# A change to a kernel

A Trainium2 kernel in Tile. Each change is traced through the code before it is run; then its result is given, and at the end why.

## The inputs

From the reference program:

~~~python
D_MODEL = 1024
BATCH = 1
SEQ = 256
DEPTH = 2
GRID_W = 64
CTX_LEN = 256
EPS = 1e-6
D_MIX = D_MODEL
W_POOL = D_MIX // 4
W_CONV = D_MIX // 4
W_NA = D_MIX // 4
W_SSD = D_MIX - W_POOL - W_CONV - W_NA
POOL_WINDOWS = (2, 4, 8, 16)
POOL_GROUP = W_POOL // len(POOL_WINDOWS)
CONV_K = 3
NA_HEADS = 4
NA_HEAD_DIM = W_NA // NA_HEADS
WIN_R = 8
WIN_C = 16
COL_BLOCK = 16
COL_BAND = 32
SSD_HEAD_DIM = 64
SSD_HEADS = W_SSD // SSD_HEAD_DIM
SSD_GROUPS = 2
SSD_STATE = 128
SSD_CONV_K = 3
SSD_CHUNK = 128
SSD_XBC = W_SSD + 2 * SSD_GROUPS * SSD_STATE
D_IN_PROJ = W_POOL + 3 * W_CONV + 3 * W_NA + W_SSD + SSD_XBC + 2 * SSD_HEADS
PROJ_SPLITS = (W_POOL, W_POOL + 3 * W_CONV, W_POOL + 3 * W_CONV + 3 * W_NA)
D_FF = 2816
N_EXPERTS = 8
TOP_K = 2
D_FF_EXPERT = 1408
kernel_name = 'hybrid_pool_conv_na_ssd_moe_dit'
~~~

The reference program's inputs, by name, type and shape:

~~~text
x: float32 [1, 256, 1024]
c: float32 [1, 1024]
ctx: float32 [1, 256, 1024]
c_ctx: float32 [1024]
w_ada: float32 [2, 1024, 6144]
b_ada: float32 [2, 6144]
g_mix: float32 [2, 1024]
g_ffn: float32 [2, 1024]
w_in: float32 [2, 1024, 2824]
w_out: float32 [2, 1024, 1024]
pool_w: float32 [2, 4, 64, 64]
pool_scale: float32 [2, 256]
conv_w: float32 [2, 3, 256]
na_rpb: float32 [2, 4, 15, 31]
ssd_conv_w: float32 [2, 3, 768]
ssd_conv_b: float32 [2, 768]
ssd_dt_bias: float32 [2, 2, 4]
ssd_a_log: float32 [2, 2, 4]
ssd_d: float32 [2, 4]
ssd_norm_g: float32 [2, 256]
ffn_w_gu: float32 [1, 1024, 5632]
ffn_w_down: float32 [1, 2816, 1024]
moe_router: float32 [1, 1024, 8]
moe_w_gu: float32 [1, 8, 1024, 2816]
moe_w_down: float32 [1, 8, 1408, 1024]
g_final: float32 [1024]
~~~

## The kernel

This version passes the check below. Parts that the changes do not touch are left out, as marked.

~~~python
from contextlib import ExitStack, contextmanager
import numpy as np
import concourse.bass as bass
import concourse.tile as tile
from concourse import mybir
F32 = mybir.dt.float32
F32R = mybir.dt.float32r
I32 = mybir.dt.int32
AF = mybir.ActivationFunctionType
OP = mybir.AluOpType
AX = mybir.AxisListType
P = 128
T = 512
NEG = -1.0e30
EPS = 1e-6
NEXP = 8
TCARGS = dict(schedule_with_timeline_sim=True)
NRAW = 5
NRAWA = (0, 2)
NRAWF = 10
PSB = dict(g=4, s=2, m=2)
TMPB = dict(t2=6, sd=4, sh=4, at=4)
NEARLY = 264
NSPLIT = 3
DFF = 2816
DFE = 1408
KORD = (4, 5, 6, 7, 0, 1, 2, 3)
OSLOT = ("xst", "Bt", "nab", "zs", None, None, "BT", "CT")
ADAFILL = (0, 1, 0, 1, 0, 1, 0, 1, 0, 1, 0, 1, 0, 1, 0, 1, 0, 0, 1, 1, 0, 0, 0, 2, 0, 0, 0, 0, 0, 0, 0, 0, 0, 0, 0, 0, 0, 0, 0, 0, 1, 1, 1, 0, 0, 1, 0, 0, 0, 1, 0, 0, 0, 1, 0, 0, 0, 0, 0, 0, 0, 2)
NATT = ((4, 4, 4, 4, 4, 4, 4, 4, 4, 4, 4, 4, 4, 4, 4, 4), (2, 2, 2, 2, 2, 2, 2, 2, 2, 2, 2, 2, 2, 2, 2, 2))
ATAGS = 'mmm'
G4 = 'gggg'
# ... lines 33 to 45 stand in the diff
DPS = 'sm'
ADAPIN = ((1,), (0, 1), (0, 1))
TASKS = {1: (0, 4), 6: (1,), 7: (2,), 8: (3,)}
CUTS = (1, 2)
LATER = 6
AHEAD = 16
MCOL = dict(z0=1792, z1=1920, q0=1024, q1=1152, k0=1280, k1=1408, xs0=2048, xs1=2176, B0=2304, B1=2432, C0=2560, C1=2688,
            pool0=0, pool1=128, h0=256, h1=384, bg0=512, bg1=640, cg0=768, cg1=896)
MFIRST = ("xs0", "xs1", "B0", "B1")
MORDER = (('C0', 'C1', 'z0', 'z1', 'q0', 'q1', 'k0', 'k1', 'h0', 'pool1', 'pool0', 'cg0', 'bg0', 'h1', 'cg1', 'bg1'), ('C0', 'C1', 'z1', 'z0', 'q1', 'k0', 'q0', 'k1', 'pool1', 'pool0', 'h0', 'cg0', 'bg0', 'h1', 'cg1', 'bg1'))
CONST = {}
def _const_pack():
    cols = []
    pos = 0
    def add(name, a):
        nonlocal pos
        a = np.asarray(a, np.float32).reshape(P, -1)
        CONST[name] = (pos, a.shape[1])
        pos += a.shape[1]
        cols.append(a)
    i = np.arange(P)
    add("sel", (i[:, None] % 32 == np.arange(8)[None, :]))
    add("ones", np.ones((P, P)))
    add("ident", np.eye(P))
    add("up", (i[:, None] <= i[None, :]))
    add("low", (i[:, None] >= i[None, :]))
    add("ups", (i[:, None] < i[None, :]))
    add("iota", np.broadcast_to(i[None, :], (P, P)))
    add("iota8", np.broadcast_to(np.arange(8)[None, :], (P, 8)))
    t = np.arange(256)
    inv = np.zeros((P, 2, 256), np.float32)
    for g, win in enumerate((2, 4, 8, 16)):
        lo = np.clip(t - win // 2, 0, 256)
        hi = np.clip(t - win // 2 + win, 0, 256)
        inv[(g % 2) * 64:(g % 2) * 64 + 64, g // 2, :] = (np.float32(1.0) / (hi - lo).astype(np.float32))[None]
    add("inv", inv)
    add("negf", np.where(i[:, None] <= i[None, :], 0.0, NEG))
    add("negr", np.where(i[:, None] >= i[None, :], 0.0, NEG))
    return np.concatenate(cols, axis=1).astype(np.float32)
CONST_ARR = np.ascontiguousarray(_const_pack())
SH_F = [("cvec", 16), ("bada", 96), ("gmix", 16), ("gffn", 16), ("gfin", 8), ("router", 64)]
LY_F = [("poolw", 256), ("pscale", 2), ("convw", 6), ("sconvw", 18), ("sconvb", 6), ("dtb", 8), ("alog", 8),
        ("ssdd", 256), ("ssdg", 256)]
# ... lines 89 to 105 left out
def pack_inputs(inp):
# ... lines 107 to 110 left out
    xx = np.concatenate([g["x"][0], g["ctx"][0]], axis=0)
# ... lines 112 to 117 left out
    put(sh, SH, "cvec", np.stack([feat(g["c"][0]), feat(g["c_ctx"])], axis=2))
    put(sh, SH, "bada", np.concatenate([feat(g["b_ada"][l]) for l in range(2)], axis=1))
    put(sh, SH, "gmix", np.concatenate([feat(g["g_mix"][l]) for l in range(2)], axis=1))
    put(sh, SH, "gffn", np.concatenate([feat(g["g_ffn"][l]) for l in range(2)], axis=1))
# ... lines 122 to 125 left out
    for l in range(2):
# ... lines 127 to 132 left out
        put(ly[l], LY, "convw", np.stack([feat(g["conv_w"][l, i]) for i in range(3)], axis=2))
        put(ly[l], LY, "sconvw", np.stack([feat(g["ssd_conv_w"][l, i]) for i in range(3)], axis=2))
# ... lines 135 to 152 left out
    for nt, ch in enumerate(ADA):
# ... lines 154 to 157 left out
    for i, n in enumerate(MFIRST):
        first[:, :, :, :, i, :] = wi[:, :, :, MCOL[n]:MCOL[n] + P].reshape(2, 4, 2, P, P).transpose(0, 1, 3, 2, 4)
    out["wi0"] = first.reshape(2, 4, P, 1024)
    vd = np.concatenate([wi[..., 1536:1792], wi[..., 2816:2824]], axis=3)
    out["wi1"] = np.ascontiguousarray(vd.reshape(2, 2, 4, P, 264).transpose(0, 1, 3, 2, 4)).reshape(2, 2, P, 1056)
    rest = np.empty((2, 16, P, 8, P), np.float32)
    for l in range(2):
        for i, n in enumerate(MORDER[l]):
# ... lines 166 to 183 left out
    out["fd"] = np.ascontiguousarray(np.concatenate(blocks, axis=0)).reshape(22, P, 1024)
# ... lines 185 to 191 left out
class Piece:
    def __init__(self, col, n, expert, whole):
        self.col, self.row, self.n, self.expert, self.whole = col, col % P, n, expert, whole
class Kern:
    def __init__(self, tc, a, dbg=None, stop=None):
        self.tc, self.nc, self.a, self.dbg = tc, tc.nc, a, dbg
        nc = self.nc
        self.V, self.A, self.G, self.E = nc.vector, nc.scalar, nc.gpsimd, nc.tensor
# ... lines 200 to 202 left out
        self.rank, self.nsel, self.flushaft, self.adaaft, self.mgu = None, 0, None, None, None
        self.adatag, self.lead, self.alead = "s", None, None
    def weights(self, ap, n=1024):
        return self.split(self.raw(ap, n, split=True), n)
    def split(self, r, n=1024):
        wh = self.splitp.tile([P, 1056], F32R, name="wh")
        wl = self.splitp.tile([P, 1056], F32R, name="wl")
        cuts = CUTS[self.ahead is not None]
        cut = n // cuts
        for i in range(cuts):
            h, lo = (t[:, i * cut:i * cut + cut] for t in (wh, wl))
# ... lines 214 to 225 left out
        return wh, wl
    def raw(self, ap, n=1024, parts=1, pool=None, split=False):
# ... lines 228 to 250 left out
        r = pool.tile([P, 1056], F32, name="raw")
# ... lines 252 to 269 left out
    def mm(self, out, l, r, start=True, stop=True):
        return self.E.matmul(out, l, r, start=start, stop=stop, skip_group_check=True)
# ... lines 272 to 287 left out
        return self.psum.tile([P, 512], F32, tag=tag, name=name, bufs=PSB[tag])
# ... lines 289 to 292 left out
    def small(self, n, name="sm", dt=F32):
        return self.smp.tile([P, n], dt, tag="sm%d" % n, name=name)
    def rsqrt(self, ms, n):
        V = self.V
        ti = self.small(n, "rsi", I32)
# ... lines 298 to 300 left out
        V.tensor_scalar(ti, ms.bitcast(I32), 1, None, op0=OP.logical_shift_right)
        if n == 2:
            V.tensor_scalar(mh, ms, -0.5, None, op0=OP.mult)
        V.tensor_scalar(y.bitcast(I32), ti, -1.0, float(0x5F3759DF), op0=OP.mult, op1=OP.add)
        for _ in range(3):
# ... lines 306 to 314 left out
    def hilo(self, pair, sl, src):
        self.A.activation(pair[:, 0, sl], src, AF.Copy)
        return self.V.tensor_tensor(pair[:, 1, sl], src, pair[:, 0, sl].bitcast(F32), op=OP.subtract)
# ... lines 318 to 325 left out
        self.V.tensor_scalar(chv, cv, 0.5, None, op0=OP.mult)
# ... lines 327 to 351 left out
    def ada_end(self, l, group, ev):
        n = len(group)
        o = self.ps(self.adatag, "adao")
        for q in range(4):
            m = self.mm(o[:, 2 * n * q:2 * n * q + 2 * n], ev[:, q * P:q * P + P], self.cst("sel")[:, 0:2 * n])
# ... lines 357 to 359 left out
        for i, nt in enumerate(group):
            self.ada_out(l, nt, o[:, 0:8 * n].rearrange("p (q i j) -> p q i j", i=n, j=2)[:, :, i])
    def ada_out(self, l, nt, ov):
# ... lines 363 to 365 left out
        for q0 in (0, 2):
            c0 = ch[q0]
            o = self.V.tensor_tensor(m[:, q0:q0 + 2, :], ov[:, q0:q0 + 2, :],
# ... lines 369 to 408 left out
    def rbcast(self, r, nt, after=None):
# ... lines 410 to 430 left out
    def normed(self, l, c0, rb, name):
        H, first, last = [], [], []
        for k in range(8):
# ... lines 434 to 436 left out
            fs, ls = [], []
            sl = [slice(j * 256, j * 256 + 256) for j in range(2)]
            for j, s in enumerate(sl):
                fs.append(self.V.scalar_tensor_tensor(h[:, s], self.x[:, k, s], ga[:, j:j + 1], rb[:, s],
                                                      op0=OP.mult, op1=OP.mult))
                hi = self.A.activation(H[k][:, 0, s], h[:, s], AF.Identity, bias=sh[:, j:j + 1])
            for j, s in enumerate(sl):
                ls.append(self.V.scalar_tensor_tensor(H[k][:, 1, s], h[:, s], sh[:, j:j + 1],
                                                      H[k][:, 0, s].bitcast(F32), op0=OP.add, op1=OP.subtract))
            first.append(fs)
            last.append(ls)
            if k == 0:
                self.inorder(fs)
                self.lead, self.alead = fs[-1], hi
            else:
                self.inorder(last[k - 2][-1:] * (k > 1) + fs + last[k - 1])
            yield H
    def three(self, out, w, c0, X, sl, start, stop):
        wh, wl = w
        s = slice(c0, c0 + P)
        first = self.mm(out, wh[:, s], X[:, 0, sl], start=start, stop=False)
        self.mm(out, wl[:, s], X[:, 0, sl], start=False, stop=False)
        self.mm(out, wh[:, s], X[:, 1, sl], start=False, stop=stop)
        return first
    def group4(self, src, X, sls, korder=range(8), w0=None):
        pst = [self.ps(t, "g4") for t in G4]
        for b in range(4):
            w = self.weights(src[b]) if b or not w0 else w0
            for kk in range(2):
                k = 2 * b + kk
                for m in range(4):
                    sl = sls[m]
                    n = sl.stop - sl.start
                    self.three(pst[m][:, :n], w, (kk * 4 + m) * P, X[korder[k]], sl, k == 0, k == 7)
        return pst
    def tile1(self, src, X, sl):
        p = self.ps("g", "g1")
        w = self.weights(src)
        n = sl.stop - sl.start
        for k in range(8):
            self.three(p[:, :n], w, k * P, X[k], sl, k == 0, k == 7)
        return p
    def setup(self, es):
        tc, nc = self.tc, self.nc
        self.persist = es.enter_context(tc.tile_pool(name="persist", bufs=1))
        self.smp = es.enter_context(tc.tile_pool(name="small", bufs=4))
        self.psum = es.enter_context(tc.tile_pool(name="psum", bufs=4, space=bass.MemoryType.PSUM))
        self.accp = es.enter_context(tc.tile_pool(name="accp", bufs=1))
        self.adap = es.enter_context(tc.tile_pool(name="adap", bufs=1))
        self.rawp = es.enter_context(tc.tile_pool(name="rawp", bufs=NRAW))
        self.splitp = es.enter_context(tc.tile_pool(name="splitp", bufs=NSPLIT))
# ... lines 488 to 506 left out
        V = self.V
# ... lines 508 to 522 left out
    def evac_conv(self, name, ps, n):
# ... lines 524 to 531 left out
        else:
            y = self.cy.rearrange("p s t -> p (s t)")
            self.V.tensor_tensor(y, ps[:, :n * 256], y, op=OP.mult)
            self.hilo(self.out(2 + c), slice(0, n * 256), y)
    def evac_pool(self, name, ps, n):
        i = int(name[-1])
        V = self.V
# ... lines 539 to 558 left out
        for h in range(2):
            r = slice(64 * h, 64 * h + 64)
# ... lines 561 to 570 left out
    def vdt(self, l, H):
        pst = [self.ps(t, "vps") for t in VT]
        for b in range(2):
            wh, wl = self.weights(self.a["wi1"][l, b], 1056)
            for kk in range(4):
                k = 4 * b + kk
                s = slice(kk * 264, kk * 264 + 264)
                for t in range(4):
                    ts = slice(t * P, t * P + P)
                    p = pst[t][:, 0:264]
                    self.mm(p, H[k][:, 0, ts], wh[:, s], start=k == 0, stop=False)
                    self.mm(p, H[k][:, 0, ts], wl[:, s], start=False, stop=False)
                    self.mm(p, H[k][:, 1, ts], wh[:, s], start=False, stop=k == 7)
# ... lines 584 to 592 left out
        self.V.scalar_tensor_tensor(zh, th, 1.0, zh, op0=OP.add, op1=OP.mult)
# ... lines 594 to 599 left out
    def attn(self, full):
        V, A = self.V, self.A
        def scores(ctx, c, qt):
# ... lines 603 to 606 left out
            for i in range(2):
                r = slice(64 * i, 64 * i + 64)
# ... lines 609 to 612 left out
        def stage1(ctx, h, qt, S):
# ... lines 614 to 618 left out
            if ctx:
                V.tensor_reduce(nm, S[:, :nk], axis=AX.X, op=OP.max, negate=True)
                A.activation(pr, S[:, :nk], AF.Exp, bias=nm, accum_out=sm)
            else:
# ... lines 623 to 625 left out
                V.tensor_reduce(nm, sb, axis=AX.X, op=OP.max, negate=True)
# ... lines 627 to 643 left out
        live = []
# ... lines 645 to 652 left out
        def pv(ctx, c):
# ... lines 654 to 664 left out
            self.hilo(self.out(4 + c), slice(o0, o0 + 256), op[:, :256])
# ... lines 666 to 685 left out
    def ssd(self, full):
        V, A, G = self.V, self.A, self.G
# ... lines 688 to 695 left out
        V.tensor_tensor(ab, ab, x, op=OP.max)
# ... lines 697 to 701 left out
        V.tensor_scalar(s, u, 2.0, None, op0=OP.add)
        V.reciprocal(s, s)
        V.tensor_tensor(s, s, u, op=OP.mult)
        q = sm(32, "dtq")
        V.tensor_tensor(q, s, s, op=OP.mult)
# ... lines 707 to 710 left out
        V.scalar_tensor_tensor(pl, pl, 1.0, s, op0=OP.add, op1=OP.mult)
        V.tensor_scalar(x, x, 0.0, None, op0=OP.max)
        dt = sm(32, "dt")
        V.scalar_tensor_tensor(dt, pl, 2.0, x, op0=OP.mult, op1=OP.add)
# ... lines 715 to 731 left out
        V.tensor_tensor(cs, cs, dt, op=OP.mult)
# ... lines 733 to 739 left out
        self.hilo(la2, slice(0, 32), la)
# ... lines 741 to 743 left out
        st = {}
# ... lines 745 to 781 left out
        def decay(c, d):
# ... lines 783 to 786 left out
            for h in range(4):
                s = slice(h * P, h * P + P)
# ... lines 789 to 792 left out
            for h in range(4):
                s = slice(h * P, h * P + P)
# ... lines 795 to 797 left out
        for c in (2, 3, 0, 1) if full else (0, 1):
            ts = slice(c * P, c * P + P)
# ... lines 800 to 805 left out
            gp = self.ps("s", "gram")
            for g in range(2):
                self.mm(gp[:, g * P:g * P + P], self.BT[:, g, ts], self.CT[:, g, ts])
            gm = self.tmp("gram", "sh")[:, :256]
            A.copy(gm, gp[:, :256])
# ... lines 811 to 829 left out
            for d in ds:
                for h in range(4):
                    s = slice(h * 64, h * 64 + 64)
# ... lines 833 to 843 left out
        for f in range(2):
# ... lines 845 to 847 left out
            self.hilo(self.out(6 + f), slice(0, nt * P), p[:, :nt * P])
    def mixer_first(self, l, acc, pre=None, fill=None):
        al = slice(0, T)
# ... lines 851 to 875 left out
    def slot(self, tag, n=None):
# ... lines 877 to 884 left out
    def mixer(self, l, full, first, fill):
# ... lines 886 to 888 left out
        V, A = self.V, self.A
        n = 2 if full else 1
        self.slots, self.O, self.n = {}, {}, n
# ... lines 892 to 900 left out
        al, la = slice(0, T), slice(0, 256 * n)
        for i, name in enumerate(MFIRST):
            self.evac_xbc(name, pst[i], 2)
        self.vdt(l, H)
        units, todo, ssd, attn = iter(()), set(MORDER[l]), True, True
        for i, name in enumerate(MORDER[l]):
# ... lines 907 to 919 left out
            todo.discard(name)
            if ssd and not todo & {"C0", "C1", "z0", "z1"}:
                ssd = self.ssd(full)
            if attn and not todo & {"q0", "q1", "k0", "k1"}:
                attn, units = None, self.attn(full)
            for _ in range(NATT[l][i]):
                next(units, None)
            fill()
        for _ in units:
# ... lines 929 to 947 left out
    def resid(self, l, c0, d, ps, n, acc=None):
        gt = self.modt[l, c0 + d]
        for j in range(n):
            s = slice(j * 256, j * 256 + 256)
            self.V.scalar_tensor_tensor(self.x[:, d, s], ps[:, s], gt[:, j:j + 1], self.x[:, d, s],
# ... lines 953 to 955 left out
    def ffn(self, l, acc, fill):
        self.adatag = FADA
        V, A = self.V, self.A
# ... lines 959 to 963 left out
        al = slice(0, T)
# ... lines 965 to 976 left out
        for gi, n in enumerate(FGROUPS):
# ... lines 978 to 1009 left out
    def route_chunk(self, k):
# ... lines 1011 to 1013 left out
        if k % 4 == 0:
            self.htr = [self.ps("sg"[k // 4], "httr") for _ in range(2)]
# ... lines 1016 to 1024 left out
    def moe_route(self, fill):
        V, A, E = self.V, self.A, self.E
        mp = self.moep
        self.ht = mp.tile([P, 2, 2, 1024], F32R, name="ht", bufs=1)
# ... lines 1029 to 1031 left out
        for n, shape, tag, bufs in late:
# ... lines 1033 to 1037 left out
        ones, ups = (mp.tile([P, P], F32R, name="r" + c, bufs=1) for c in ("ones", "ups"))
# ... lines 1039 to 1043 left out
        def s16(name):
            t = mp.tile([P, 16], F32, name=name, bufs=1)
            return t, t.rearrange("p (t e) -> p t e", t=2)
        def s64(name):
            t = mp.tile([P, 128], F32, tag="sorting", name=name, bufs=1)
            return t[:, 0:64].rearrange("p (i e) -> p i e", i=8), t.rearrange("p (t i e) -> p t i e", t=2, i=8)
        def s8(name):
            return mp.tile([P, 8], F32, name=name, bufs=1)
# ... lines 1052 to 1059 left out
        for j in range(2):
            mxv = mp.tile([P, 2], F32, name="topv%d" % j, bufs=1)
            turn.append(V.tensor_reduce(mxv, Lv, axis=AX.X, op=OP.max))
# ... lines 1063 to 1065 left out
            ix = mp.tile([P, 2], F32, name="topi%d" % j, bufs=1)
            turn.append(V.tensor_reduce(ix, eqv, axis=AX.X, op=OP.min))
# ... lines 1068 to 1073 left out
        mk = mp.tile([P, 16], F32R, name="emask", bufs=1)
        turn.append(V.tensor_tensor(mk, masks[0][0], masks[1][0], op=OP.add))
        self.flushaft = turn[-1]
        rp = self.ps("m", "rank")
# ... lines 1078 to 1094 left out
        q, _ = s64("longer")
        turn.append(V.tensor_tensor(q, key[:, None, :].to_broadcast([P, 8, 8]),
                                    key[:, :, None].to_broadcast([P, 8, 8]), op=OP.is_gt))
        sel, ops = self.select(0, rk)
        turn.append(ops.pop(0))
        pos = s8("lpos")
        turn.append(V.tensor_reduce(pos, q, axis=AX.X, op=OP.add))
        turn.append(ops.pop(0))
        oh = mp.tile([P, 64], F32, name="order", bufs=1)
# ... lines 1104 to 1106 left out
        def by_order(src, name):
            _, q = s64(name)
# ... lines 1109 to 1111 left out
            return x, xv, [a, V.tensor_reduce(xv, q, axis=AX.X, op=OP.add)]
        self.rank, rsv, ops = by_order(rkv, "ranks")
        turn += ops
        turn += self.select(0, self.rank, sel, 1)[1]
        for hh, t in LOORD[0]:
            parts(hh, t)
        q, _ = s64("oheid")
        turn.append(V.tensor_tensor(q, ohv, io8[:, None, :].to_broadcast([P, 8, 8]), op=OP.mult))
        eid = s8("eid")
        turn.append(V.tensor_reduce(eid, q, axis=AX.X, op=OP.add))
        eidi = mp.tile([P, 8], I32, name="eidi", bufs=1)
        turn.append(V.tensor_copy(eidi, eid))
        for hh, t in LOORD[1]:
            parts(hh, t)
        self.xslots = self.xslots + [self.early]
        self.eid = {0: 0}
        for i in range(1, 8):
            self.eid[i] = self.nc.values_load(eidi[0:1, i:i + 1], engines=[mybir.EngineType.SP], min_val=1, max_val=7)
        self.inorder(turn)
        sel = self.select_flat(0, sel)
        self.parts = {0: self.pieces(0)}
        self.moe_gather(self.parts[0], sel, True)
        self.ada_flush()
        e2 = mp.tile([P, 2], F32, name="ge2", bufs=1)
        V.tensor_tensor(e2, vals[1], vals[0], op=OP.subtract)
        A.activation(e2, e2, AF.Exp)
        g1 = mp.tile([P, 2], F32, name="gg1", bufs=1)
        V.tensor_scalar(g1, e2, 1.0, None, op0=OP.add)
        V.reciprocal(g1, g1)
        V.tensor_tensor(e2, e2, g1, op=OP.mult)
        gate, gv = s16("gate")
        t1, t1v = s16("gtmp")
        V.tensor_tensor(gv, masks[0][1], g1[:, :, None].to_broadcast([P, 2, 8]), op=OP.mult)
        V.tensor_tensor(t1v, masks[1][1], e2[:, :, None].to_broadcast([P, 2, 8]), op=OP.mult)
        V.tensor_tensor(gate, gate, t1, op=OP.add)
        self.gate, gsv, _ = by_order(gv, "gates")
        self.back = {0: self.moe_back(0, sel, 1)}
        self.dump("d_gate", gate)
        self.dump("d_rank", rk)
        cnt = s8("lcnt")
        V.tensor_copy(cnt, rp[:, 0:8])
        yield
        cap = s8("slots")
        for i in range(8):
            if i == 0 or CAPS[i] != CAPS[i - 1]:
                self.G.memset(cap[:, i:8], float(CAPS[i]))
        ov = s8("over")
        q, _ = s64("lens")
        self.inorder([self.glu, V.tensor_tensor(q, ohv, cnt[:, None, :].to_broadcast([P, 8, 8]), op=OP.mult)])
        V.tensor_reduce(ov, q, axis=AX.X, op=OP.add)
# ... lines 1162 to 1172 stand in the diff
            V.tensor_reduce(at, ky, axis=AX.X, op=OP.min)
            V.tensor_scalar(at, at, 64.0, None, op0=OP.add)
            oj = self.small(8, "ovo")
            V.tensor_scalar(oj, io8, at, None, op0=OP.is_equal)
            V.tensor_tensor(oj, oj, ov, op=OP.mult)
            V.tensor_tensor(ov, ov, oj, op=OP.subtract)
            ky = self.small(8, "ove")
            V.tensor_tensor(ky, eid, oj, op=OP.mult)
            V.tensor_reduce(nv[:, j:j + 1], ky, axis=AX.X, op=OP.add)
            for src, dst in ((restv, self.orank), (gsv, self.ogate)):
                pk = self.small(16, "ovp")
# ... lines 1184 to 1190 stand in the diff
        return src[:, t * 8 + i:t * 8 + i + 1]
    def select(self, g, rank, sel=None, n0=0):
        n = len(GROUPS[g])
        first = sel is None
        if first:
            self.nsel += 1
            if self.nsel % 2:
                sel = self.accp.tile([P, 2, 2, P], F32R, tag="acc", name="sel")
            else:
# ... lines 1200 to 1212 stand in the diff
        return sel, ops
    def select_flat(self, g, sel):
        return [sel[:, t, :len(GROUPS[g])].rearrange("p e s -> p (e s)") for t in range(2)]
    def one_hot(self, out, place, skip=0):
        return self.V.tensor_scalar(out, self.cst("iota")[:, :out.shape[-1]], float(skip + 1), place, op0=OP.add,
                                    op1=OP.is_equal)
    def select_back(self, sel, gates):
        n = len(gates)
        selT = self.moep.tile([P, 2, 256], F32R, name="selT", bufs=2)
        gs = self.moep.tile([P, 2], F32, name="gslot", bufs=2)
        gp = self.ps("m", "gsps")
        p = self.ps("m", "seltr")
# ... lines 1225 to 1234 stand in the diff
        return selT, gs
# ... lines 1236 to 1252 stand in the diff
        for ps in pieces:
            if ps[0].whole:
                t = self.moep.tile([P, 1, 8, P], F32, name="xgw" if last else "xgv", bufs=1)
            for c in ps:
                if not c.whole:
                    c.x = self.moep.tile([P, 2, 8, P], F32R, tag="xg", name="xg", bufs=2)[:, :, :, :c.n]
                else:
                    c.x = t[:, :, :, c.row:c.row + c.n]
        m = None
        for kp in range(4):
            p = self.ps("s", "gath")
            for i in range(2):
                k = 2 * kp + i
                for j, (q, t) in enumerate((q, t) for q in range(2) for t in range(2)):
                    prev, m = m, self.mm(p[:, i * n:i * n + n], self.ht[:, q, t, k * P:k * P + P], sel[t],
                                         start=j == 0, stop=j == 3)
                    if prev is not None:
                        self.inorder([prev, m])
                    elif self.mgu is not None:
                        self.inorder([self.mgu, m])
            pv = p[:, :2 * n].rearrange("p (k s) -> p k s", k=2)
            for c in sorted((c for ps in pieces for c in ps), key=lambda c: c.whole):
                src = pv[:, :, c.col:c.col + c.n]
                if c.whole:
                    sh = self.modt[1, 24 + 2 * kp, 2][:, :, 0:1].to_broadcast([P, 2, c.n])
                    self.V.tensor_tensor(c.x[:, 0, 2 * kp:2 * kp + 2], src, sh, op=OP.add)
                    continue
                for i in range(2):
                    k = 2 * kp + i
                    sh = self.modt[1, 24 + k][:, 0:1]
                    self.A.activation(c.x[:, 0, k], src[:, i], AF.Identity, bias=sh)
                    self.V.scalar_tensor_tensor(c.x[:, 1, k], src[:, i], sh, c.x[:, 0, k].bitcast(F32),
                                                op0=OP.add, op1=OP.subtract)
    def expert(self, eids, passes, ys, last=False):
        V, A, E = self.V, self.A, self.E
        mp, a = self.moep, self.a
        whole, split = set(), set()
        for pieces, _ in passes:
            if pieces[0].whole:
                w = mp.tile([P, 1, 11, P], F32, name="aTw" if last else "aTv", bufs=1)
            for c in pieces:
                (whole if c.whole else split).add(c.expert)
                if c.whole:
                    c.a = w[:, :, :, c.row:c.row + c.n]
                else:
                    c.a = mp.tile([P, 2, 11, P], F32R, name="aT", bufs=1)
        def trans(pieces, h, j, n):
            p = self.ps("m", "atr")
            for i in range(n):
                E.transpose(p[:, i * P:i * P + P], h[:, i * P:i * P + P], self.cst("ident"))
            src = p[:, :n * P].rearrange("p (f s) -> p f s", f=n)
            if pieces[0].whole:
                A.copy(w[:, 0, 2 * j:2 * j + n], src)
                return
            a, = (c.a for c in pieces)
            A.copy(a[:, 0, 2 * j:2 * j + n], src)
            V.tensor_tensor(a[:, 1, 2 * j:2 * j + n], src, a[:, 0, 2 * j:2 * j + n].bitcast(F32), op=OP.subtract)
        def blocks(gu, *at):
            ws = {}
            for e in eids:
                if gu and self.w0:
                    ws[e] = None, self.w0.pop(0)
                    continue
                nt, b = at
                if gu:
                    ap = a["mg0"][self.eid[e], nt, b] if nt < 5 else a["mg1"][self.eid[e], b]
                    n, parts = 1024, 1
                elif last:
                    n = min(2, 11 - nt)
                    ap = a["md"][self.eid[e], nt:nt + n, :, b * 512:b * 512 + 512].rearrange("f p c -> p f c")
                    n, parts = n * 512, n
                else:
                    ap, n, parts = a["md"][self.eid[e], nt], 1024, 1
                r = self.raw(ap, n, parts, split=e not in whole)
# ... lines 1327 to 1345 stand in the diff
            ps = [self.ps("g", "mgu") for _ in passes]
            for b in range(8 // kb):
                ws = blocks(True, nt, b)
                for p, (pieces, _) in zip(ps, passes):
                    for kk in range(kb):
                        k = b * kb + kk
                        products(p[:, :2 * hw], pieces, lambda c: c.x[:, :, k], ws,
                                 slice(kk * 2 * hw, kk * 2 * hw + 2 * hw), k == 0, k == 7)
                if (last or b % 2) and b < 8 // kb - 1:
                    yield
            for p, (pieces, _) in zip(ps, passes):
                th = self.tmp("mth")[:, :hw]
                A.activation(th, p[:, :hw], AF.Tanh, scale=0.5)
                V.scalar_tensor_tensor(th, th, 1.0, p[:, :hw], op0=OP.add, op1=OP.mult)
                self.glu = V.scalar_tensor_tensor(th, th, 0.5, p[:, hw:2 * hw], op0=OP.mult, op1=OP.mult)
                trans(pieces, th, nt, hw // P)
            yield
        def gated(y, h, p, gate):
            s = slice(h * 512, h * 512 + 512)
            A.activation(y[:, 0, s], p, AF.Copy, scale=gate)
            V.scalar_tensor_tensor(y[:, 1, s], p, gate, y[:, 0, s].bitcast(F32), op0=OP.mult, op1=OP.subtract)
        def out_tile():
            return mp.tile([P, 2, 1024], F32R, name="ymoe", bufs=2)
        if last:
            pieces, gate = passes[0]
            ys += [mp.tile([P, 2, 512], F32R, tag="ymoe", name="ylast", bufs=2),
                   mp.tile([P, 512], F32, tag="aT", name="ylast1", bufs=1)]
            for h in range(2):
                p = self.ps("g", "mdn")
                for f in range(11):
                    if f % 2 == 0:
                        ws = blocks(False, f, h)
                    products(p, pieces, lambda c: c.a[:, :, f], ws, slice(f % 2 * 512, f % 2 * 512 + 512), f == 0, f == 10)
                    if f % 2:
                        yield
                for q in range(2):
                    s = slice(q * 256, q * 256 + 256)
                    y = self.tmp("yg")[:, :256] if h == 0 else ys[1][:, s]
                    self.ylast = V.scalar_tensor_tensor(y, p[:, s], gate(), self.rowg[:, 2 * h + q],
                                                        op0=OP.mult, op1=OP.mult)
                    if h == 0:
                        self.hilo(ys[0], s, y)
                yield
            return
        py = [[self.ps("g", "mdn") for h in range(2)] for _ in passes]
        for f in range(11):
            ws = blocks(False, f, 0)
            for pys, (pieces, _) in zip(py, passes):
                for h in range(2):
                    products(pys[h], pieces, lambda c: c.a[:, :, f], ws, slice(h * 512, h * 512 + 512), f == 0, f == 10)
            if f % 2:
                yield
        for pys, (_, gate) in zip(py, passes):
            ys.append(out_tile())
            for h in range(2):
                gated(ys[-1], h, pys[h], gate())
    def moe_scatter(self, ys, selT, pairs=range(4)):
        for dp in pairs:
            p = self.ps("s", "scat")
            for i in range(2):
                d = 2 * dp + i
                s = slice(d * P, d * P + P)
                pr = [(y[:, part, s], st) for y, st in zip(ys, selT) for part in range(2)]
                for n, (l, r) in enumerate(pr):
# ... lines 1410 to 1415 left out
    def moe_prep(self, g, gather=True):
        sel = self.select_flat(g, self.select(g, self.rank)[0])
        if gather:
            self.parts[g] = self.pieces(g)
            self.moe_gather(self.parts[g], sel)
        self.back[g] = self.moe_back(g, sel)
    def moe_job(self, g, which, ys, back, last=False):
# ... lines 1423 to 1425 left out
        for pieces, _ in passes:
            eids += [c.expert for c in pieces if c.expert not in eids]
        return self.expert(eids, passes, ys, last)
    def moe(self, later):
        n = len(GROUPS) - 1
        step, ys, to, ylast = 0, [], [], []
        last = self.moe_job(0, (1,), ylast, n, True)
        for g, which, back in JOBS:
            for _ in self.moe_job(g, which, ys, g):
                if step == LATER:
                    next(later)
                if step in PREPS:
                    self.moe_prep(PREPS[step])
                for _ in range(LAST.count(step)):
# ... lines 1440 to 1445 left out
        for _ in range(22 - len(LAST)):
# ... lines 1447 to 1449 left out
        V, A = self.V, self.A
        selT = self.back[n][0][:, 0]
# ... lines 1452 to 1455 left out
        def scatter(h):
            for t in range(2):
                l = selT[:, t * P:t * P + P]
                if h:
                    mms = [self.mm(self.xt[h][t][:, s], l.bitcast(F32), ylast[1][:, s], start=False, stop=s.start > 0)
                           for s in (slice(0, 256), slice(256, 512))]
                else:
                    mms = [self.mm(self.xt[h][t], l, ylast[0][:, i], start=False, stop=i == 1) for i in range(2)]
                self.inorder([self.turned[h][t], self.mgu] + mms)
                self.mgu = mms[-1]
# ... lines 1466 to 1475 left out
        tasks = {0: lambda: self.row(self.rowg, lambda h: self.modt[1, 40 + 4 * h, 4], "s"),
                 1: lambda: self.turn_tokens(0), 2: lambda: scatter(0), 3: lambda: self.turn_tokens(1),
                 4: lambda: self.row(self.rowf, lambda h: self.shv("gfin")[:, 4 * h:4 * h + 4], "g")}
        for i in range(12):
            next(last)
            for j in TASKS.get(i, ()):
                tasks[j]()
        for t in range(2):
            y, x = (self.halves(v) for v in (self.xg[:, t], self.xt[0][t]))
            self.inorder([self.ylast, V.tensor_tensor(y, x, self.rowf[:, 0:2], op=OP.mult)])
        scatter(1)
        self.final(ms)
    def square(self, src, total):
        self.A.activation(self.tmp("fsq")[:, :src.shape[-1]], src, AF.Square, accum_out=total)
    def to_tokens(self):
        self.xslots = []
        self.rowg, self.rowf = self.x[:, 0:4, 256:512], self.x[:, 4:8, 256:512]
        self.xt, self.turned = [], []
    def row(self, row, col, tag):
        for h in range(2):
            p = self.ps(tag, "rows")
            hi = self.small(4, "rowh", F32R)
            lo = self.small(4, "rowl", F32R)
            self.V.tensor_copy(hi, col(h))
            self.V.tensor_tensor(lo, col(h), hi.bitcast(F32), op=OP.subtract)
            for i, c in enumerate((hi, lo)):
                d = self.tpool.tile([P, 544], F32R, tag="t2", name="diag", bufs=TMPB["t2"])[:, :512]
                self.V.tensor_tensor(d.rearrange("p (a b) -> p a b", a=4), self.cst("ident")[:, None, :].to_broadcast([P, 4, P]),
                                     c.bitcast(F32)[:, :, None].to_broadcast([P, 4, P]), op=OP.mult)
                m = self.mm(p, self.ones, d, start=i == 0, stop=i == 1)
                self.inorder([self.mgu, m])
            self.A.copy(row[:, 2 * h:2 * h + 2], p.rearrange("p (a b) -> p a b", a=2))
    def turn_tokens(self, h):
        self.xt.append([self.ps("sm"[h], "xtok") for _ in range(2)])
        self.turned.append([])
        for t in range(2):
            ms = [self.mm(self.xt[h][t][:, i * P:i * P + P], self.x[:, 4 * h + i, t * P:t * P + P], self.cst("ident"),
                          start=i == 0, stop=False) for i in range(4)]
            self.inorder([self.mgu] + ms)
            self.turned[h].append(ms[-1])
    def moe_more(self, j, eid):
        sel = self.accp.tile([P, 2, 2, P], F32R, tag="acc", name="selo")[:, :, 0]
# ... lines 1518 to 1524 stand in the diff
        ys = []
        for _ in self.expert([8 + j], [([c], lambda: gs[:, 0:1])], ys):
            pass
        for h in range(2):
            for t in range(2):
                p = self.ps("s", "scat")
                for i in range(2):
                    self.mm(p, selT[:, 0, t * P:t * P + P], ys[0][:, i, h * 512:h * 512 + 512], start=i == 0, stop=i == 1)
                y, x = (v.rearrange("p (a b) -> p a b", a=2) for v in (self.tmp("yg")[:, :512], p))
                self.V.tensor_tensor(y, x, self.rowg[:, 2 * h:2 * h + 2], op=OP.mult)
                self.V.tensor_tensor(self.kept(h, t), self.kept(h, t), y, op=OP.add)
    def kept(self, h, t):
        return self.x[:, 4 * t + 2 * h:4 * t + 2 * h + 2, :256]
    def halves(self, v):
        return v.rearrange("p (a b) -> p a b", a=2)
    def final(self, ms=None):
        V = self.V
        kept = ms is None
        if kept:
            ss, ms = self.small(4, "fss"), self.small(2, "fms")
            for h in range(2):
                for t in range(2):
                    sq = self.halves(self.tmp("fsq")[:, :512])
                    V.tensor_tensor(sq, self.kept(h, t), self.kept(h, t), op=OP.mult)
                    V.tensor_reduce(ss[:, 2 * h + t:2 * h + t + 1], sq, axis=AX.XY, op=OP.add)
            V.tensor_scalar(ms, ss[:, 0:2], 1.0 / 1024, EPS, op0=OP.mult, op1=OP.add)
            V.scalar_tensor_tensor(ms, ss[:, 2:4], 1.0 / 1024, ms, op0=OP.mult, op1=OP.add)
        r = self.rsqrt(ms, 2)
        def store(t, c, y):
            self.nc.sync.dma_start(out=self.a["out"][t, :, c:c + y.shape[-1]], in_=y)
        if not kept:
            for c in (0, 256):
                y = self.xg[:, 1, c:c + 256]
                V.tensor_scalar(y, y, r[:, 1:2], None, op0=OP.mult)
                store(1, c, y)
            last = self.A.activation(self.xg[:, 0], self.xg[:, 0], AF.Copy, scale=r[:, 0:1])
            store(0, 0, self.xg[:, 0])
        for h in range(0 if kept else 1, 2):
            for t in range(2):
                y = self.rawp.tile([P, 1056], F32, name="raw")[:, :512]
                V.scalar_tensor_tensor(self.halves(y), self.kept(h, t) if kept else self.halves(self.xt[h][t]), r[:, t:t + 1],
                                       self.rowf[:, 2 * h:2 * h + 2], op0=OP.mult, op1=OP.mult)
# ... lines 1567 to 1571 left out
    def run(self):
        tc, nc, a = self.tc, self.nc, self.a
        with ExitStack() as es:
            self.setup(es)
            acc = self.accp.tile([P, T], F32, name="acc")
            todo = iter([(l, g, i) for l, g in ADAGROUPS for i in range(len(g))])
            turns = iter(ADAFILL)
            def fill():
                self.ada_flush()
                for _ in range(next(turns)):
                    self.ada(*next(todo))
            with tc.tile_pool(name="act", bufs=8) as self.act:
                with tc.tile_pool(name="layp", bufs=1) as self.layp:
                    with tc.tile_pool(name="raw0", bufs=16) as raw0:
                        def ada0(b):
                            self.ada(0, (b,), 0, raw0)
                            self.ada_flush()
                        for k in range(0, 8, 2):
                            nc.sync.dma_start(out=self.x[:, k:k + 2, :],
                                              in_=a["xt"][:, k * T:k * T + 2 * T].rearrange("p (k t) -> p k t", k=2))
                        nc.sync.dma_start(out=self.shared, in_=a["shv"])
                        nc.sync.dma_start(out=self.consts[:, :NEARLY], in_=a["consts"][:, :NEARLY])
                        self.silu_c()
                        for k in range(8):
                            self.sumsq(acc, self.x[:, k, :], k)
                        first = self.mixer_first(0, acc, ada0)
                        o = CONST["negf"][0]
                        nc.sync.dma_start(out=self.consts[:, NEARLY:], in_=a["consts"][:, NEARLY:o])
                        neg = self.tmp("neg")[:, :2 * P]
                        nc.sync.dma_start(out=neg, in_=a["consts"][:, o:])
                        self.constr = self.layp.tile([P, 5 * P], F32R, name="constr")
                        o = CONST["ident"][0]
                        self.A.activation(self.constr[:, :3 * P], self.consts[:, o:o + 3 * P], AF.Copy)
                        self.A.activation(self.constr[:, 3 * P:], neg, AF.Copy)
                    self.load_layer(0)
                    with tc.tile_pool(name="mix", bufs=1) as self.mix, self.more_raw("rawa", NRAWA[0]):
                        acc = self.mixer(0, True, first, fill)
                    self.dump("d_x1", self.x)
                    self.load_layer(1)
                    with tc.tile_pool(name="aTp", bufs=6) as self.atp, self.more_raw("rawf", NRAWF):
                        acc = self.ffn(0, acc, fill)
                        self.dump("d_x2", self.x)
                        self.adatag = "s"
                        first = self.mixer_first(1, acc, fill=fill)
                    with tc.tile_pool(name="mix2", bufs=1) as self.mix, self.more_raw("rawb", NRAWA[1]):
                        self.acc = self.mixer(1, False, first, fill)
                    self.dump("d_x3", self.x)
                with tc.tile_pool(name="moep", bufs=1) as self.moep:
# ... lines 1620 to 1633 stand in the diff
        if j:
            with more.Else():
                self.final()
_INS = ["shv", "consts", "xt", "lyv", "nab", "ada", "wi0", "wi1", "wi2", "wo", "fg0", "fg1", "fd", "mg0", "mg1", "md"]
def kernel(**inputs):
    import concourse.bacc as bacc
    from concourse.bass_utils import run_bass_kernel_spmd
    packed = pack_inputs(inputs)
    nc = bacc.Bacc("TRN2", target_bir_lowering=False, num_devices=1)
    arrays, aps = {}, {}
    for name in _INS:
        v = packed[name]
        arrays["in_%s_dram" % name] = v
        aps[name] = nc.dram_tensor("in_%s_dram" % name, v.shape, mybir.dt.from_np(v.dtype), kind="ExternalInput").ap()
    aps["out"] = nc.dram_tensor("out_0_dram", (2, P, 1024), F32, kind="ExternalOutput").ap()
    with tile.TileContext(nc, **TCARGS) as tc:
        Kern(tc, aps).run()
    r = run_bass_kernel_spmd(nc, [arrays], core_ids=[0])
    o = np.asarray(r.results[0]["out_0_dram"])
    return o.reshape(1, 256, 1024)
~~~

## The check

Each version is built for the chip and then run in the instruction-level simulator with its race detector on. The run must end, and the outputs must be finite and agree with the reference within bounds. A version can fail by a data race, a semaphore race, a deadlock, NaN or inf, wrong values, a read of memory that it has not written, or a refusal by the build. The simulator fills memory that was never written with NaN and refuses most reads of bytes that still belong to an earlier tile. Tile gives a tile its slot at its first write; tiles of one tag take their slots in the order in which the code first writes them, while other ready work may be reordered; a deadlock over slots is found when the kernel is built.

## Change 1, to the kernel above

~~~diff
--- before.py
+++ after.py
@@ -33,13 +33,15 @@
 ADAGROUPS = ((0, (4, 5, 6, 7)), (0, (8, 9, 10, 11)), (1, (0, 1)), (1, (2, 3)), (1, (4, 5, 6)), (1, (7, 8, 9)), (1, (10, 11)))
 FADA = 'm'
 FGROUPS = (6, 6, 6, 4)
-CAPS = (128, 192, 128, 128, 128, 64, 64, 64)
-PASSES = (((0, 0), (0, 64)), ((1, 0), (1, 64)), ((1, 128), (7, 0)), ((2, 0), (2, 64)), ((3, 0), (3, 64)),
-          ((4, 0), (4, 64)), ((5, 0), (6, 0)))
-GROUPS = ((0, 6), (3,), (1, 2), (4, 5), (6,))
-JOBS = ((0, (0,), 0), (1, (0,), 1), (2, (0, 1), 1), (3, (0,), 0), (3, (1,), 1))
-PREPS = {8: 1, 26: 2, 44: 3}
-LAST = (3, 8, 8, 8, 9, 10, 13, 15, 16, 16, 19, 22, 22, 22, 24, 28, 53, 55, 60)
+CAPS = (128, 160, 128, 128, 96, 64, 32, 32)
+PASSES = (((0, 0, 128),), ((1, 0, 128),), ((1, 128, 32), (4, 0, 96)), ((2, 0, 128),), ((3, 0, 128),),
+          ((5, 0, 64), (6, 0, 32), (7, 0, 32)))
+QUART = 32
+NOV = 4
+GROUPS = ((0, 5), (3,), (1, 2), (4,), (5,))
+JOBS = ((0, (0,), 0), (1, (0,), 1), (2, (0, 1), 1), (3, (0,), 1))
+PREPS = {8: 1, 26: 2, 40: 3}
+LAST = (3, 6, 9, 12, 15, 17, 19, 21, 24, 27, 30, 33, 36, 39, 42, 45, 48, 51, 54, 57, 60)
 NW0 = 3
 LOORD = (((0, 1),), ((1, 0), (1, 1)))
 VT = 'sggg'
@@ -1162,11 +1164,11 @@
         V.tensor_tensor(ov, ov, cap, op=OP.is_gt)
         rest, restv = s16("restq")
         self.inorder([self.glu, V.tensor_tensor(restv, rsv, cap[:, None, :].to_broadcast([P, 2, 8]), op=OP.subtract)])
-        nv = mp.tile([P, 4], F32, name="overf", bufs=1)
-        V.tensor_reduce(nv[:, 3:4], ov, axis=AX.X, op=OP.add)
-        self.orank = mp.tile([P, 3, 2], F32, name="orank", bufs=1)
-        self.ogate = mp.tile([P, 3, 2], F32, name="ogate", bufs=1)
-        for j in range(3):
+        nv = mp.tile([P, NOV + 1], F32, name="overf", bufs=1)
+        V.tensor_reduce(nv[:, NOV:NOV + 1], ov, axis=AX.X, op=OP.add)
+        self.orank = mp.tile([P, NOV, 2], F32, name="orank", bufs=1)
+        self.ogate = mp.tile([P, NOV, 2], F32, name="ogate", bufs=1)
+        for j in range(NOV):
             ky = self.small(8, "ovk")
             V.scalar_tensor_tensor(ky, ov, -64.0, io8, op0=OP.mult, op1=OP.add)
             at = self.small(1, "ova")
@@ -1184,7 +1186,7 @@
                 pv = pk.rearrange("p (t e) -> p t e", t=2)
                 V.tensor_tensor(pv, src, oj[:, None, :].to_broadcast([P, 2, 8]), op=OP.mult)
                 V.tensor_reduce(dst[:, j, :], pv, axis=AX.X, op=OP.add)
-        self.novi = mp.tile([P, 4], I32, name="overi", bufs=1)
+        self.novi = mp.tile([P, NOV + 1], I32, name="overi", bufs=1)
         V.tensor_copy(self.novi, nv)
         yield
     def column(self, src, t, i):
@@ -1200,13 +1202,11 @@
                 sel = self.adap.tile([P, 2, 2, P], F32R, tag="adaev", name="sel")
         ops = []
         for i in range(n0, 1 if first and not self.rank else n):
-            (ia, oa), (ib, ob) = PASSES[GROUPS[g][i]]
             for t in range(2):
-                if ia == ib:
-                    ops.append(self.one_hot(sel[:, t, i, :], self.column(rank, t, ia), oa))
-                else:
-                    ops.append(self.one_hot(sel[:, t, i, 0:64], self.column(rank, t, ia), oa))
-                    ops.append(self.one_hot(sel[:, t, i, 64:128], self.column(rank, t, ib), ob))
+                c = 0
+                for e, skip, w in PASSES[GROUPS[g][i]]:
+                    ops.append(self.one_hot(sel[:, t, i, c:c + w], self.column(rank, t, e), skip))
+                    c += w
         if self.mgu is not None:
             self.inorder([self.glu, ops[0]])
         self.lead = ops[-1]
@@ -1225,10 +1225,12 @@
         for i in range(n):
             for t in range(2):
                 st = sel[t][:, i * P:i * P + P].bitcast(F32)
-                w = P // len(gates[i])
-                for h, gt in enumerate(gates[i]):
-                    hs = slice(h * w, h * w + w)
-                    self.mm(gp[hs, i:i + 1], st[:, hs], gt[t], start=t == 0, stop=t == 1)
+                c = 0
+                for w, gt in gates[i]:
+                    u = w if w == P else QUART
+                    for _ in range(w // u):
+                        self.mm(gp[c:c + u, i:i + 1], st[:, c:c + u], gt[t], start=t == 0, stop=t == 1)
+                        c += u
                 self.E.transpose(p[:, i * 256 + t * P:i * 256 + t * P + P], st, self.cst("ident"))
         self.V.tensor_copy(gs[:, :n], gp[:, 0:n])
         self.A.copy(selT[:, :n, :], p[:, :n * 256].rearrange("p (e t) -> p e t", e=n))
@@ -1236,17 +1238,16 @@
     def moe_back(self, g, sel, n=2):
         gates = []
         for p in GROUPS[g][:n]:
-            ids = [i for i, _ in PASSES[p]]
-            gates.append([[self.column(self.gate, t, i) for t in range(2)] for i in (ids if ids[0] != ids[1] else ids[:1])])
+            gates.append([(w, [self.column(self.gate, t, e) for t in range(2)]) for e, _, w in PASSES[p]])
         return self.select_back(sel, gates)
     def pieces(self, g):
         out = []
         for n, p in enumerate(GROUPS[g]):
-            (ia, _), (ib, _) = PASSES[p]
-            if ia == ib:
-                out.append([Piece(n * P, P, ia, False)])
-            else:
-                out.append([Piece(n * P + 64 * h, 64, i, True) for h, i in enumerate((ia, ib))])
+            out.append([])
+            c = n * P
+            for e, _, w in PASSES[p]:
+                out[-1].append(Piece(c, w, e, w < P))
+                c += w
         return out
     def moe_gather(self, pieces, sel, last=False):
         n = sel[0].shape[-1]
@@ -1327,19 +1328,16 @@
                 ws[e] = r, self.split(r) if e in split else None
             return ws
         def product(out, c, x, w, s, start, stop):
-            out = out[c.row:c.row + c.n]
             if c.whole:
-                return [lambda: self.mm(out, x[:, 0], w[0][:, s], start=start, stop=stop)]
+                return [self.mm(out[c.row + q:c.row + q + QUART], x[:, 0, q:q + QUART], w[0][:, s], start=start, stop=stop)
+                        for q in range(0, c.n, QUART)]
             wh, wl = (t[:, s] for t in w[1])
-            return [lambda: self.mm(out, x[:, 0], wh, start=start, stop=False),
-                    lambda: self.mm(out, x[:, 0], wl, start=False, stop=False),
-                    lambda: self.mm(out, x[:, 1], wh, start=False, stop=stop)]
+            return [self.mm(out, x[:, 0], wh, start=start, stop=False),
+                    self.mm(out, x[:, 0], wl, start=False, stop=False),
+                    self.mm(out, x[:, 1], wh, start=False, stop=stop)]
         def products(out, pieces, get, ws, s, start, stop):
-            todo = [product(out, c, get(c), ws[c.expert], s, start, stop) for c in pieces]
-            for i in range(3):
-                for fs in todo:
-                    if i < len(fs):
-                        self.mgu = fs[i]()
+            for c in pieces:
+                self.mgu = product(out, c, get(c), ws[c.expert], s, start, stop)[-1]
         for nt in range(6):
             hw = 256 if nt < 5 else P
             kb = 2 if nt < 5 else 4
@@ -1518,7 +1516,7 @@
         for t in range(2):
             self.one_hot(sel[:, t, :], self.orank[:, j, t:t + 1])
         sl = [sel[:, t, :] for t in range(2)]
-        selT, gs = self.select_back(sl, [[[self.ogate[:, j, t:t + 1] for t in range(2)]]])
+        selT, gs = self.select_back(sl, [[(P, [self.ogate[:, j, t:t + 1] for t in range(2)])]])
         c = Piece(0, P, 8 + j, False)
         self.eid[8 + j] = eid
         self.moe_gather([[c]], sl)
@@ -1620,14 +1618,14 @@
                     later = self.moe_route(fill)
                     next(later)
                     self.moe(later)
-                    nov = nc.values_load(self.novi[0:1, 3:4], min_val=0, max_val=3)
+                    nov = nc.values_load(self.novi[0:1, NOV:NOV + 1], min_val=0, max_val=NOV)
                     self.moe_over(0, nov)
     def moe_over(self, j, nov):
         nc = self.nc
         with self.tc.If(nov > j) as more:
             eid = nc.values_load(self.novi[0:1, j:j + 1], engines=[mybir.EngineType.SP], min_val=0, max_val=7)
             self.moe_more(j, eid)
-            if j < 2:
+            if j < NOV - 1:
                 self.moe_over(j + 1, nov)
             else:
                 self.final()
~~~

### Trace

1. The hunks, in order.
   - Constants: `CAPS`, `PASSES` (now triples of expert, skip, width), new `QUART` and `NOV`, `GROUPS`, `JOBS`, `PREPS`, `LAST`.
   - `nv`, `orank`, `ogate`, `novi`: widths 4 and 3 become `NOV + 1` and `NOV`; the overflow loop runs four times.
   - `select`: the one-hot columns are built per piece.
   - `select_back`: gate matmuls go into `gp` in strips of 128 or 32 partitions.
   - `moe_back`, `pieces`: they follow the triples.
   - `product`, `products`: whole pieces are multiplied in 32-row strips, and pieces go one after another.
   - `moe_more`: the gate list gains a width.
   - `run`, `moe_over`: bounds follow `NOV`.

2. Do widths and caps agree? The widths of each pass sum to 128: 128; 128; 32+96; 128; 128; 64+32+32. Per order position they give 128, 128+32=160, 128, 128, 96, 64, 32, 32, which is `CAPS`. Pass 2 takes position 1 with skip 128, and `float(skip + 1)` shifts the iota to match.

3. Are four overflow jobs enough? There are 512 assignments, and `self.eid = {0: 0}` fixes position 0, with positions 1 to 7 taken as descending. {1,5,6,7} needs at least 161+4·65+2·33=487, possible. {0,1,6,7} needs 129+161+6·33=488, possible. {4,5,6,7} needs 4·97+65+66=519, and {0,5,6,7} needs 129+5·65+66=520, both too many. Five do not fit. The largest remainder is 256-128=128 slots, one `P` tile. `values_load(... max_val=NOV)` reads column `NOV`, which `V.tensor_reduce(nv[:, NOV:NOV + 1]...` writes. `if j < NOV - 1` ends with `self.final()` at j=3. The counts hold.

4. Strips in `select_back`: for pass 5, c runs 0, 32 (expert 5, width 64), 64, 96. Each strip starts on a quadrant. The Trainium skill's PSUM page says a `first_mm` clears the bits of the bank in just the quadrants it writes. Column i=1 with `start` clears the bits of column 0, but column 0 was finished at t=1. The values stay.

5. Strips in `product`: pass 2 has rows 0 to 31 for expert 1, and 32 to 127 for expert 4 as out[32:64], out[64:96], out[96:128], with x slices 0, 32, 64. Output starts 0/32/64/96 are legal column tiles, K is 128, N at most 512 fp32 is one bank. Groups open together sit in different quadrants, so every `start` at k=0 spares the others. A split piece has n=128 and row 0, so dropping its row slice changes nothing. Numbers are right here.

6. Do the preps precede their jobs? Yields of a non-last `expert`: nt 0 to 4 give two each (b=1 and the end), nt 5 gives one: 11. The down loop yields at f=1,3,5,7,9: five. That is 16 per job. Taking `step` as one per yield, jobs span 0–15, 16–31, 32–47, 48–63. Preps at 8, 26, 40 precede jobs 1, 2, 3. `xg` has two buffers and each group now needs one split tile. At step 40 group 1's tile is finished. This closes.

7. Does `last` receive the right number of advances? It yields 4 per nt for nt 0 to 4 and 2 for nt 5, so 22, then 12 more. `LAST` now has 21 entries, and `range(22 - len(LAST))` adds one; then the loop of 12. The count is right.

8. Do the PSUM slots of tag "g" suffice? `PSB` gives four. `last` writes its "mgu" tile at the first advance of an nt and frees it at the fourth, so advances 4i+1 to 4i+4 hold one bank. The advances in order: 3,6,9,12 | 15,17,19,21 | 24,27,30,33 | 36,39,42,45 | 48,51,54,57 | 60. For nt 3 a "g" bank is held from step 36 to step 45.

9. Job 2 runs passes 1 and 2 together. Its gate/up phase ends at step 42 (local yield 10). The next resume executes `py = [[self.ps("g", "mdn") for h in range(2)] for _ in passes]`: four "g" tiles, all first written at f=0 and held until f=10. With nt 3 of `last` still holding one, five are wanted and four exist. The fourth, pass 2 with h=1, must wait for `last` to finish nt 3.

10. The old `LAST` has exactly 16 entries up to step 28, which are four complete nts, then nothing until 53. No bank of `last` was open through the old job 2 (32–47). The new list removes that property.

11. Can the scheduler get out by running the advance of step 45 early? That advance's b=3 block needs a raw weight tile, first written in code order after job 2's raws of f=0 to 5 (f=0,1 before step 43; 2,3 before 44; 4,5 before 45). `eids` for job 2 is experts 1 and 4, so two raws per f: twelve. Each f's raws are read by pass 2's h=1 product: expert 4 and the 32-row piece of expert 1 both use `w[0]`, the raw tile. That product is the blocked one from f=0, and later f accumulate into the same unallocated tile. So none of the twelve is released, and the thirteenth raw needs a slot.

12. `rawp` has `NRAW = 5`. Extra slots are assigned in left-out lines, so the total is not visible; the escape needs 13 or more. With fewer, the raw for nt 3 b=3 waits for job 2's raws, these wait for the fourth `py` bank, and that bank waits for nt 3's tile. That is a cycle.

13. Other places: `orank` and `novi` grow by a few bytes. The gate list of `moe_more` is `(P, [...])`, so u is 128, as before. The one-hot views hold `w` columns, and every column of `sel` in use is written before `select_back` reads it. No race appears, since Tile orders all these tiles.

14. Ranking: no arithmetic or legality fault was found. The fault met is the "g" slot shortage in job 2 from step 43, closed into a loop by the raw slots. The one doubt is the unseen number of extra raw slots. Forecast: the build should find a deadlock over slots.

Verdict before the run: it deadlocks (chance of passing: 24 in 100).

### Result

The version deadlocked.

~~~text
DeadlockException: Deadlock detected!
Tile rowh_10597 (needed by I-10599, InstTensorCopy from kernel.py::1497) is waiting for a slot of tag 'sm4' of pool 'small' (bufs=4); all of that tag's slots are held by rowh_10573, rowh_10585, rowl_10574, rowl_10586.
Tile raw_9640 (needed by I-9641, InstDMACopy from kernel.py::259) is waiting for a slot of tag 'raw' (without tag= or offset=, a tile's tag is its name) of pool 'rawp' (bufs=5); all of that tag's slots are held by raw_9494, raw_9502, raw_9518, raw_9526, raw_9638.
Tile mdn_9493 (needed by I-9514, InstMatmult from kernel.py::273) is waiting for a slot of tag 'g' of pool 'psum' (bufs=4); all of that tag's slots are held by mdn_9490, mdn_9491, mdn_9492, mgu_8993.
If the tiles on a line above must be live at the same time, raise bufs= for their tag or give some of them another tag.
  line 1647, in kernel: with tile.TileContext(nc, **TCARGS) as tc:
~~~

## Trying a fix

Steps 9 to 12 found it: `mdn_9493` is job 2's fourth `py` bank; `mdn_9490` to `mdn_9492` are its three sisters, and `mgu_8993` is nt 3 of `last`, open until step 45. `raw_9640` closes the loop. `rowh_10597` likely only queues behind that product.

~~~diff
--- before.py
+++ after.py
@@ -42,5 +42,5 @@
 JOBS = ((0, (0,), 0), (1, (0,), 1), (2, (0, 1), 1), (3, (0,), 1))
 PREPS = {8: 1, 26: 2, 40: 3}
-LAST = (3, 6, 9, 12, 15, 17, 19, 21, 24, 27, 30, 33, 36, 39, 42, 45, 48, 51, 54, 57, 60)
+LAST = (3, 6, 9, 12, 15, 17, 19, 21, 24, 27, 30, 33, 36, 38, 40, 42, 48, 51, 54, 57, 60)
 NW0 = 3
 LOORD = (((0, 1),), ((1, 0), (1, 1)))
~~~

Sixteen advances, four complete nts, now fall by step 42, before job 2 asks for its four banks, and the next falls at step 48, after they are evacuated. Job 3 needs two, plus one for `last`. The total stays 21. Risks are the denser raw demand at steps 36 to 42, the prep sharing step 40, and a wrong value or race in the strips that the deadlock hid. Chance of passing: 70 in 100.

The patched version passed the check.

The pass confirms that closing nt 3 of `last` by step 42 removes the deadlock, and it showed no wrong value or race in the strips. The patched version was not run on a chip. The patch cures the fault for the check. It gives up the overlap of that advance with job 2's down phase. Moving 45 to 42 alone would also have completed the nt, but was not run. That `step` rises by one per yield, on which these placements rest, is taken from left-out lines. That `rowh_10597` only queues behind the product stays a guess at left-out lines.

## Why change 1 failed

A slot of tag g stays taken from a tile's first write to its last use, so the slots of all open phases add up. Job 2's down phase wants every `g` slot that `PSB = dict(g=4, s=2, m=2)` gives, and 4 + 2 + 2 are all eight PSUM banks. Before the change, `last` was between two nts throughout that phase and held none.

On a chip. The build stops while the instructions are being ordered, so no program exists and nothing reaches a chip.

The trace in hindsight. The forecast of a deadlock was right. Steps 8 and 9 decided it, and the patched version, which changes only `LAST`, bears them out.

Step 11's "a raw weight tile" and step 12's "the escape needs 13 or more" set the bound too low. A block of `last` loads a raw for each of the three experts of pass 5. The first, very likely raw_9638, the thirteenth by count after job 2's twelve, got a slot while raw_9640 still waited, so thirteen slots were not enough. Step 12 said that the number of extra raw slots was not visible; the result settles that doubt, since the raws did run out.

The counts of 16 yields per job, 22 + 12 advances, 21 entries and twelve raws recount correctly.

To carry over. When an interleaving schedule such as `LAST` is retimed, list for each job phase how many tiles of a PSUM tag the interleaved generator keeps open plus what the job opens, and check the sum against the tag's slots. A sum above the slots is only a wait where the work that frees a slot can still run; it is a deadlock where that work itself waits on the job, as here through the raw tiles.
